# A change to a kernel

A Trainium2 kernel in raw Bass. Each change is traced through the code before it is run; then its result is given, and at the end why.

## The inputs

From the reference program:

~~~python
D_MODEL = 1024
BATCH = 1
SEQ = 512
DEPTH = 1
CHUNK = 64
Q_BLOCK = 128
ROPE_THETA = 10000.0
EPS = 1e-6
GN_EPS = 1e-5
NEG_BIG = -1e30
A_HEADS = 8
A_HEAD_DIM = 64
IDX_HEADS = 8
IDX_DIM = 64
TOPK_MAX = 256
A_WIDTH = A_HEADS * A_HEAD_DIM
R_HEADS = 4
R_QK_DIM = 128
R_V_DIM = 256
R_WIDTH = R_HEADS * R_V_DIM
D_FF = 2816
PLE_DIM = 256
IN_SPLITS = (
    A_HEADS * A_HEAD_DIM,
    A_HEAD_DIM,
    A_HEAD_DIM,
    IDX_HEADS * IDX_DIM,
    IDX_DIM,
    IDX_HEADS,
    R_HEADS * R_QK_DIM,
    R_HEADS * R_QK_DIM,
    R_HEADS * R_V_DIM,
    R_HEADS * R_V_DIM,
    D_MODEL,
    D_MODEL,
)
IN_WIDTH = sum(IN_SPLITS)
N_MIXERS = 4
NORM_EPS = 1e-6
GLA_HEADS = 4
GLA_DK = D_MODEL // 2
GLA_DV = D_MODEL
GLA_RANK = 16
GLA_TAU = 16.0
GLA_CHUNK = 64
GLA_IN = 2 * GLA_DK + 2 * GLA_DV + GLA_RANK
RWKV_HEAD = 64
RWKV_HEADS = D_MODEL // RWKV_HEAD
RWKV_DECAY_RANK = 64
RWKV_A_RANK = 64
RWKV_GATE_RANK = 128
RWKV_GN_EPS = 64e-5
RWKV_SHIFT_MIXES = 6
SB_HEADS = 16
def setup_inputs(seed=0):
    out = dict(first_inputs(seed))
    for name, value in second_inputs(seed + 1).items():
        if name != "x":
            out[name + "_2"] = value
    return out
def setup_inputs(seed=0):
    import zlib
    import numpy as np
    out = dict(_drawn_inputs(seed))
    spreads = {}
    factors = {'ffn1_norm': 3.48,
     'ret_gn': 4.979,
     'ffn2_norm': 3.613,
     'ple_norm': 31.231,
     'l0_gla_out_norm_2': 5.097,
     'l0_norm2_2': 4.155,
     'l0_ffn_conv_b_2': 4.284,
     'final_norm_2': 8.376}
    for name, (base, spread) in spreads.items():
        noise = np.random.default_rng([zlib.crc32(name.encode()), seed]).standard_normal(out[name].shape)
        drawn = base * np.exp(spread * noise) if base else spread * noise
        out[name] = jnp.asarray(drawn.astype(out[name].dtype))
    for name, factor in factors.items():
        out[name] = (out[name] * factor).astype(out[name].dtype)
    return out
~~~

## The kernel

This version passes the check below. Parts that the changes do not touch are left out, as marked.

~~~python
from contextlib import ExitStack
import numpy as np
import concourse.bass as bass
from concourse import mybir
F32 = mybir.dt.float32
F32R = mybir.dt.float32r
I32 = mybir.dt.int32
ALU = mybir.AluOpType
ACT = mybir.ActivationFunctionType
AX_X = mybir.AxisListType.X
P = 128
S = 512
NT = S // P
D = 1024
KD = D // P
FF = 2816
KF = FF // P
CHUNK = 64
TOPK = min(256, S // 4)
TOPK_STEPS = 8
A_HEADS, A_DIM = 8, 64
AVW = A_DIM + A_HEADS
R_HEADS, R_QK, R_V = 4, 128, 256
G_HEADS, G_DK, G_DV, G_RANK, G_TAU = 4, 128, 256, 16, 16.0
PLE = 256
NORM_EPS, GN_EPS = 1e-6, 1e-5
NEG_BIG = -1e30
SCORE_MAX = 3.0e38
TAKEN = -3.0e38
RING = 4
BANKS = 4
SLAB = 8 * P
DOWN_SLABS = 3
DOWN_LAST = (KF - 2 * 8) * P
TWO_PI = 2.0 * np.pi
PI_A = 6.28125
PI_B = float(np.float32(np.floor((TWO_PI - PI_A) * 2 ** 21) / 2 ** 21))
PI_C = float(np.float32(TWO_PI - PI_A - PI_B))
PI_MAX = 3.1415925
VECTORS = [("ffn1_norm", KD), ("mix_norm", KD), ("ret_gn", KD), ("ffn2_norm", KD), ("ple_norm", KD),
           ("final_norm", KD), ("l0_norm1", KD), ("gla_out_norm", KD), ("l0_norm2", KD), ("final_norm_2", KD),
           ("b_alpha", 4), ("conv_w0", 2 * KF), ("conv_w1", 2 * KF), ("conv_w2", 2 * KF), ("conv_b", 2 * KF)]
COL = {name: sum(n for _, n in VECTORS[:i]) for i, (name, _) in enumerate(VECTORS)}
NCOLS = sum(n for _, n in VECTORS)
C_ID, C_MASK, C_INV_A, C_INV_R, C_SGN_A, C_SGN_R, NCONST = 0, P, P + CHUNK, P + CHUNK + 1, P + CHUNK + 2, P + CHUNK + 3, P + CHUNK + 4
MIX = [("rg", 0, 0),
# ... lines 47 to 90 left out
PLE_STEPS = [("pgate", 0), ("pgate", 1), ("pproj", 0), ("pproj", 1)] + [("pgate", m) for m in range(2, KD)]
GLA = [("alow",), ("gv", 0), ("alpha",), ("gk", 0), ("cum",), ("gq", 0), ("gpre", 0), ("gv", 1), ("gsc", 0),
# ... lines 93 to 99 left out
PROJECTS = {"avw": (1, 1), "rv": (2, 2), "rg": (1, 1), "kk": (1, 1), "iq": (1, 1), "rq": (1, 1), "rk": (1, 1),
# ... lines 101 to 103 left out
GATES = ("rg", "ga", "gb", "pgate", "gr")
ROPE = ("kk", "iq", "aq", "rq", "rk")
class Plan:
    def __init__(self):
        self.slabs = self.tiles = self.mids = 0
        self.release = []
        self.width = []
        self.first = {}
    def up(self, name):
        self.first[name] = (self.slabs, self.tiles)
        for _ in range(2 * KF):
            self.tiles += 1
            self.release.append(("tile", self.tiles))
            self.width.append(SLAB)
        self.slabs += 2 * KF
    def down(self, name):
        self.first[name] = (self.slabs, self.tiles)
        for _ in range(KD):
            self.tiles += 1
            for s in range(DOWN_SLABS - 1):
                self.mids += 1
                self.release.append(("mid", self.mids))
                self.width.append(SLAB)
            self.release.append(("tile", self.tiles))
            self.width.append(DOWN_LAST)
        self.slabs += KD * DOWN_SLABS
    def steps(self, name, steps):
        self.first[name] = (self.slabs, self.tiles)
        for step in steps:
            slabs, tiles = PROJECTS.get(step[0], (0, 0))
            self.first[step] = (self.slabs, self.tiles)
            self.tiles += tiles
            for _ in range(slabs):
                self.release.append(("tile", self.tiles))
                self.width.append({"avw": KD * AVW, "alow": KD * G_RANK}.get(step[0], SLAB))
            self.slabs += slabs
def layer_program(nc, A, out):
    plan = Plan()
# ... lines 142 to 150 left out
    N = plan.slabs
    with ExitStack() as ctx:
        def sb(name, shape, dt=F32, on=ctx):
            return on.enter_context(nc.sbuf_tensor(name, shape, dt))
        def sem(name):
            return ctx.enter_context(nc.semaphore(name))
# ... lines 157 to 162 left out
        tmp = sb("tmp", [P, 6, S])
        side = sb("side", [P, 2, S])
        ssum = sb("ssum", [P, S])
        rstd = sb("rstd", [P, S])
        ones = sb("ones", [P, P])
        cols = sb("cols", [P, NCOLS])
# ... lines 169 to 172 left out
        gate_t, up_t, sq = tmp[:, 0:2, :], tmp[:, 2:4, :], tmp[:, 4:6, :]
# ... lines 174 to 182 left out
            hid_hi = sb("hid_hi", [P, KF, S], F32R, region)
            hid_lo = sb("hid_lo", [P, KF, S], F32R, region)
# ... lines 185 to 191 left out
                bias = sb("bias", [P, NT * (NT + 1) // 2 * P], F32, inner)
# ... lines 193 to 230 left out
        acc = ctx.enter_context(nc.psum_tensor("acc", [P, BANKS, S], F32))
        aux = ctx.enter_context(nc.psum_tensor("aux", [P, 4, S], F32))
# ... lines 233 to 238 left out
        ple_loaded = sem("ple_loaded")
        out_stored = sem("out_stored")
        consts_set = sem("consts_set")
        hi_ready = sem("hi_ready")
        lo_ready = sem("lo_ready")
        slab_used = sem("slab_used")
        tile_done = sem("tile_done")
        tile_freed = sem("tile_freed")
        u_hi_ready = sem("u_hi_ready")
        u_ready = sem("u_ready")
        sq_ready = sem("sq_ready")
        sq_added = sem("sq_added")
        stat_done = sem("stat_done")
        ms2_ready = sem("ms2_ready")
        root_ready = sem("root_ready")
        rstd_ready = sem("rstd_ready")
        dve_step = sem("dve_step")
        gate_act = sem("gate_act")
        prod_ready = sem("prod_ready")
        prod_hi = sem("prod_hi")
        hid_ready = sem("hid_ready")
        conv_step = sem("conv_step")
        conv_done = sem("conv_done")
        angle_ready = sem("angle_ready")
        table_ready = sem("table_ready")
        swapped = [sem("swapped0"), sem("swapped1")]
        rotated = sem("rotated")
        rope_ready = sem("rope_ready")
        keys_copied = sem("keys_copied")
        avt_done = sem("avt_done")
        avt_ready = sem("avt_ready")
        idx_scored = sem("idx_scored")
        idx_relu = sem("idx_relu")
        idx_added = sem("idx_added")
        lg_done = sem("lg_done")
        lg_read = sem("lg_read")
        neg_ready = sem("neg_ready")
        exp_done = sem("exp_done")
        p_ready = sem("p_ready")
        pt_done = sem("pt_done")
        pt_ready = sem("pt_ready")
        mean_ready = sem("mean_ready")
        rv_ready = sem("rv_ready")
# ... lines 282 to 310 left out
        SQ = [0, 8, 16, 24, 32, 48, 56, 64]
        rope_steps = [s for s in MIX if s[0] in ROPE]
        gate_steps = [s[1:] if s[0] == "gate" else s for s in MIX + PLE_STEPS + GLA if s[0] in ("rg", "gate", "pgate", "gr")]
        split_steps = []
        for s in MIX:
            if s[0] == "rlo":
                split_steps += [(s, 0), (s, 1)]
            elif s[0] in ("attend", "mg"):
                split_steps += [(s, 0)]
        split_steps += [(("gt", c), 0) for c in range(KD)]
        made_steps = [s for s in split_steps if s[0][0] != "attend"]
        lo_steps = [s for s in split_steps if s[0][0] != "rlo"]
        index_units = {b: A_HEADS * i for i, b in enumerate((3, 2, 1))}
        logit_steps = [s for s in MIX if s[0] == "logits"]
        attend_steps = [s for s in MIX if s[0] == "attend"]
        pt_base = {}
        for s in attend_steps:
            pt_base[s] = sum(2 * (t[1] + 1) for t in attend_steps[:attend_steps.index(s)])
        FFNS = 3
        def nth(steps, step):
            return steps.index(step)
        def gates_before(step):
            before = {"rg": 1, "ga": 1, "gb": 1, "pgate": 2, "gr": 2}[step[0]]
            return before * KF + nth(gate_steps, step)
        z_gate = tmp.rearrange("p a b -> p (a b)")[:, 2 * S:3 * S + 2]
        z_up = tmp.rearrange("p a b -> p (a b)")[:, 3 * S + 2:4 * S + 4]
        TABLES = [(C_INV_A, 0.25, cos_a, None), (C_INV_A, 0.0, sin_a, C_SGN_A),
                  (C_INV_R, 0.25, up_t[:, 0, :], None), (C_INV_R, 0.0, up_t[:, 1, :], C_SGN_R)]
        GATES_FFN = [0, KF + nth(gate_steps, ("pgate", 0)), 2 * KF + len(gate_steps)]
        bias_at = {0: 0, 1: P, 2: 3 * P, 3: 6 * P}
        wts_at = {0: 0, 1: 4 * P, 2: 7 * P, 3: 9 * P}
        probs_at = {3: 0, 0: 8 * S, 2: 0, 1: 6 * S}
        def probs_of(b, hd):
            n = (b + 1) * P
            return probs[:, probs_at[b] + hd * n:probs_at[b] + (hd + 1) * n]
        def state_bank(c):
            at = (c // 2) % 2 * G_DV
            return aux[:, c // 4 * 2 + c % 2, at:at + G_DV]
        def blk(b):
            return slice(b * P, (b + 1) * P)
        def load_count(n):
            return 16 * (n // RING + 1)
        block = ctx.enter_context(nc.Block())
        @block.sync
        def _(sp):
            def load(n, src):
                if n >= RING:
                    sp.wait_ge(lo_ready, n - RING + 1)
                sp.dma_start(w_raw[:, n % RING, 0:plan.width[n]], src).then_inc(raw_loaded[n % RING], 16)
            def load_up(name, w, first=0):
                n0 = plan.first[name][0]
                with sp.Fori(first // RING, 2 * KF // RING) as i:
                    for j in range(RING):
                        sp.wait_ge(lo_ready, i * RING + (n0 + j - RING + 1))
                        sp.dma_start(w_raw[:, (n0 + j) % RING, :], w[i * RING + j]).then_inc(raw_loaded[(n0 + j) % RING], 16)
            def load_down(name, w):
                n0 = plan.first[name][0]
                with sp.Fori(0, 2) as i:
                    for j in range(4 * DOWN_SLABS):
                        width, at = plan.width[n0 + j], (j % DOWN_SLABS) * SLAB
                        sp.wait_ge(lo_ready, i * (4 * DOWN_SLABS) + (n0 + j - RING + 1))
                        sp.dma_start(w_raw[:, (n0 + j) % RING, 0:width],
                                     w[i * 4 + j // DOWN_SLABS][:, at:at + width]).then_inc(raw_loaded[(n0 + j) % RING], 16)
            load(0, A["w_up1"][0])
            sp.dma_start(cols[:, :], A["vectors"]).then_inc(vec_loaded, 16)
            for c in range(KD):
                sp.dma_start(h[:, c, :], A["xT"][c]).then_inc(x_loaded[c], 16)
# ... lines 378 to 387 left out
            def load_mix(upto):
                while loaded[0] < min(upto, mix_end):
                    n = loaded[0]
                    load(n, A["w_avw"] if n == avw else A["w_mix"][n - mix0 - (n > avw)])
                    loaded[0] += 1
            load_mix(mix0 + 3)
            sp.wait_ge(tile_done, plan.first["mix"][1])
            sp.dma_start(dec[:, :], A["decay"][0]).then_inc(dec_loaded, 16)
            for step in MIX:
                n, t = plan.first[step]
                load_mix(n + 6)
                if step[0] in ROPE:
# ... lines 400 to 402 left out
                    for g in range(P // half):
                        to, of = g * half, (g ^ 1) * half
                        sp.dma_start(up_t[to:to + half, z % 2, :], gate_t[of:of + half, z % 2, :]).then_inc(swapped[z % 2], 16)
                if step == ("rot", "kk"):
                    sp.wait_ge(rope_ready, 1)
# ... lines 408 to 416 left out
            for n in range(ple0, ple0 + 4):
                load(n, A["w_ple"][n - ple0])
            sp.wait_ge(tile_done, plan.first["ple"][1])
            sp.dma_start(p_raw[:, :, :], A["pT"]).then_inc(ple_loaded, 16)
            for n in range(ple0 + 4, plan.first["gla"][0]):
# ... lines 422 to 437 left out
        def _(pool):
# ... lines 439 to 441 left out
            def lo_part(slot, width, count):
                pool.wait_ge(hi_ready, count)
                pool.tensor_tensor(w_lo[:, slot, 0:width], w_raw[:, slot, 0:width], w_hi[:, slot, 0:width].bitcast(F32),
                                   ALU.subtract).then_inc(lo_ready, 1)
            def lo_run(n0, n1):
                rounds = (n1 - n0) // RING
                if rounds:
                    with pool.Fori(0, rounds) as i:
                        for j in range(RING):
                            lo_part((n0 + j) % RING, SLAB, i * RING + (n0 + j + 1))
                for n in range(n0 + rounds * RING, n1):
                    lo_part(n % RING, SLAB, n + 1)
            def lo_down(n0):
                with pool.Fori(0, 2) as i:
                    for j in range(4 * DOWN_SLABS):
                        lo_part((n0 + j) % RING, plan.width[n0 + j], i * (4 * DOWN_SLABS) + (n0 + j + 1))
            def rotate(of):
# ... lines 459 to 468 left out
                pool.tensor_tensor(dst, x, cos, ALU.mult)
                pool.wait_ge(swapped[z % 2], 16 * sum(2 if s[0] in ("rq", "rk") else 4 for s in rope_steps[z % 2:z + 1:2]))
                pool.tensor_tensor(y, y, sin, ALU.mult).then_inc(rotated, 1)
                pool.wait_ge(rotated, z + 1)
                pool.tensor_tensor(dst, dst, y, ALU.add).then_inc(rope_ready, 1)
            def at(name):
                return plan.first[name][0]
# ... lines 476 to 478 left out
            for step in MIX:
# ... lines 480 to 483 left out
                if step[0] == "rv":
                    for i in range(2):
                        pool.wait_ge(mean_ready, 2 * step[1] + i + 1)
                        part, mean = rv[:, step[1] % 2, 2 * i:2 * i + 2, :], v_mean[:, 4 * (step[1] % 2) + 2 * i:4 * (step[1] % 2) + 2 * i + 2]
                        pool.tensor_tensor(part, part, mean.unsqueeze(2).to_broadcast([P, 2, R_V]), ALU.add).then_inc(rv_ready, 1)
                if step[0] == "rlo":
                    for half in range(2):
                        pool.wait_ge(split_hi, nth(split_steps, (step, half)) + 1)
                        c = 2 * step[1] + half
                        pool.tensor_tensor(yr_lo[:, c, :], y_sq[:, half, :], yr_hi[:, c, :].bitcast(F32), ALU.subtract).then_inc(yr_ready, 1)
                if step[0] == "rot":
                    rotate(step[1:])
# ... lines 496 to 502 left out
        def _(act):
            done = [0]
            def hi_part(slot, width, count, used):
                act.wait_ge(raw_loaded[slot], count)
                if used is not None:
                    act.wait_ge(used[0], used[1])
                act.activation(w_hi[:, slot, 0:width], w_raw[:, slot, 0:width], ACT.Copy).then_inc(hi_ready, 1)
            def split_slabs(upto):
                while done[0] < min(upto, N):
                    n = done[0]
                    used = None
                    if n >= RING:
                        kind, count = plan.release[n - RING]
                        used = (tile_done if kind == "tile" else slab_used, count)
                    hi_part(n % RING, plan.width[n], load_count(n), used)
                    done[0] += 1
            def norm_chunk(k, c, gain, tile=None):
                if tile is not None:
                    act.wait_ge(tile_freed, tile + 1)
                if gain is not None:
                    act.activation(u_hi[:, c, :], h[:, c, :], ACT.Copy, scale=gain).then_inc(u_hi_ready, 1)
                e = SQ[k] + c
                if e >= 2:
                    act.wait_ge(sq_added, e - 1)
                act.activation(sq[:, e % 2, :], h[:, c, :], ACT.Square).then_inc(sq_ready, 1)
            def root(k):
                act.wait_ge(stat_done, k + 1)
                act.activation(sq[:, 1, :], aux[:, 0, :], ACT.Sqrt, bias=eps[:, 0:1], scale=1.0 / D).then_inc(root_ready, 1)
            def ffn_up(f, name, conv=False):
                n0, t0 = plan.first[name]
                def pair(b, i2, i4, split_a, split_b):
                    if conv:
                        split_a()
                        act.wait_ge(conv_done, i4 + (2 * b + 1))
                        act.activation(tmp[:, 0, :], tmp[:, 0, :], ACT.Silu).then_inc(gate_act, 1)
                    else:
                        split_a()
                        act.wait_ge(tile_freed, i4 + (t0 + 2 * b + 1))
                        act.activation(gate_t[:, b, :], gate_t[:, b, :], ACT.Silu).then_inc(gate_act, 1)
                    act.wait_ge(prod_ready, i2 + (f * KF + b + 1))
                    src = tmp[:, 1, :] if conv else up_t[:, b, :]
                    act.activation(hid_hi[:, i2 + b, :], src, ACT.Copy).then_inc(prod_hi, 1)
                    split_b()
                rounds = KF // 2
                with act.Fori(0, rounds - 1) as i:
                    for b in range(2):
                        def ahead(j):
                            n = n0 + RING + j
                            hi_part(n % RING, SLAB, i * 16 + load_count(n), (tile_done, i * 4 + (t0 + j + 1)))
                        pair(b, i * 2, i * 4, lambda: ahead(2 * b), lambda: ahead(2 * b + 1))
                done[0] = n0 + 4 * rounds
                for b in range(2):
                    p = 2 * (rounds - 1) + b
                    pair(b, 2 * (rounds - 1), 4 * (rounds - 1), lambda: split_slabs(n0 + 2 * p + 5), lambda: split_slabs(n0 + 2 * p + 6))
            def ffn_down(name, k, gain):
                n0, t0 = plan.first[name]
                for m in range(KD):
                    if m < KD - 1:
                        split_slabs(n0 + DOWN_SLABS * (m + 1) + RING)
                    norm_chunk(k, m, gain(m), t0 + m)
                    if m == KD - 1:
                        split_slabs(n0 + DOWN_SLABS * (m + 1) + RING)
                    if name == "down1" and 1 <= m <= len(TABLES):
                        table(m - 1)
            def table(i):
                dst, scale = TABLES[i][2:]
                act.wait_ge(angle_ready, i + 1)
                act.activation(dst, gate_t[:, 1, :], ACT.Sin, scale=1.0 if scale is None else consts[:, scale:scale + 1]).then_inc(table_ready, 1)
            def split_to_hi(step, half, dst, src):
                act.wait_ge(split_in, nth(made_steps, (step, half)) + 1)
                act.activation(dst, src, ACT.Copy).then_inc(split_hi, 1)
            def col(name, c):
                return cols[:, COL[name] + c:COL[name] + c + 1]
            split_slabs(1)
            act.wait_ge(vec_loaded, 16)
            for c in range(KD):
                act.wait_ge(x_loaded[c], 16)
                act.activation(u_hi[:, c, :], h[:, c, :], ACT.Copy, scale=col("ffn1_norm", c)).then_inc(u_hi_ready, 1)
            split_slabs(2)
            for c in range(KD):
# ... lines 583 to 587 left out
            ffn_up(0, "up1")
            act.wait_ge(hid_ready, KF)
            act.dma_start(gate_t[:, 0, :].bitcast(I32), A["positions"]).then_inc(pos_loaded, 16)
            ffn_down("down1", 1, lambda m: col("mix_norm", m))
            act.wait_ge(stat_done, 2)
            act.activation(small[:, 0:NT], aux[:, 1, 0:NT], ACT.Sqrt, bias=eps[:, 0:1], scale=1.0 / D)
            act.activation(sq[:, 1, :], aux[:, 0, :], ACT.Sqrt, bias=eps[:, 0:1], scale=1.0 / D).then_inc(root_ready, 1)
            for step in MIX:
                kind = step[0]
# ... lines 597 to 599 left out
                if kind == "rg":
                    buf = srg[:, step[1] % 2, step[2], :]
                    act.wait_ge(tile_freed, t + 1)
                    act.activation(buf, buf, ACT.Silu).then_inc(gate_act, 1)
                elif kind == "gate":
                    buf = up_t[:, 0 if step[1] == "ga" else 1, :]
                    act.wait_ge(tile_freed, plan.first[step[1:]][1] + 1)
                    act.activation(buf, buf, ACT.Sigmoid).then_inc(gate_act, 1)
                elif kind == "index":
                    nk = (step[1] + 1) * P
                    for hd in range(2 * step[2], 2 * step[2] + 2):
                        j = index_units[step[1]] + hd
                        act.wait_ge(idx_scored, j + 1)
                        if j >= 2:
                            act.wait_ge(idx_added, j - 1)
                        act.activation(sq[:, j % 2, 0:nk], aux[:, 2 + j % 2, 0:nk], ACT.Relu, scale=A_DIM ** -0.5).then_inc(idx_relu, 1)
                elif kind == "rsq":
                    act.wait_ge(ry_done, step[1] + 1)
# ... lines 618 to 633 left out
                elif kind == "attend":
                    b = step[1]
                    for g in range(2 * (b + 1)):
                        gg = pt_base[step] + g
                        act.wait_ge(pt_done, gg + 1)
                        act.activation(pt[:, gg % 2, :], aux[:, gg % 2, :], ACT.Copy).then_inc(pt_ready, 1)
                    act.wait_ge(tile_freed, t + 1)
                    act.activation(ya_hi[:, :, blk(b)], tmp[:, 0, :].rearrange("p (c q) -> p c q", c=4), ACT.Copy).then_inc(split_hi, 1)
                elif kind == "mg":
                    split_to_hi(step, 0, mg_hi[:, step[1], :], gate_t[:, step[1] % 2, :])
# ... lines 644 to 650 left out
            for c in range(2):
                act.activation(p_hi[:, c, :], p_raw[:, c, :], ACT.Copy).then_inc(p_split, 1)
            root(7)
            def gla_squares(m):
                act.wait_ge(h_updated, m + 1)
                for e, scale in ((0, 1.0), (1, col("final_norm", m))):
                    act.wait_ge(sq_added, SQ[4] + 2 * m + e - 1)
                    act.activation(sq[:, e, :], h[:, m, :], ACT.Square, scale=scale).then_inc(sq_ready, 1)
            def gla_hi(c):
                act.wait_ge(h_updated, c + 1)
                act.activation(u_hi[:, c, :], h[:, c, :], ACT.Copy, scale=small[:, 48 + c:49 + c]).then_inc(u_hi_ready, 1)
            for step in PLE_STEPS:
                n, t = plan.first[step]
                if step[0] == "pgate":
                    m = step[1]
                    if m == KD - 1:
                        act.wait_ge(tile_done, t + 1)
                        for c in range(3):
                            gla_hi(c)
                    split_slabs(n + PROJECTS["pgate"][0] + RING)
                    act.wait_ge(tile_freed, t + 1)
                    act.activation(gate_t[:, m % 2, :], gate_t[:, m % 2, :], ACT.Sigmoid).then_inc(gate_act, 1)
                    if 2 <= m < KD - 1:
                        gla_squares(m)
# ... lines 675 to 685 left out
            for step in GLA:
# ... lines 687 to 690 left out
                if kind == "alpha":
                    for c in range(G_HEADS):
                        act.wait_ge(tile_freed, t + c + 1)
                        act.activation(tmp[:, c, :], gcum[:, c, :], ACT.Abs).then_inc(al_ln, 1)
                    for c in range(G_HEADS):
                        act.wait_ge(al_ln, c + 1)
                        act.activation(tmp[:, c, :], tmp[:, c, :], ACT.Exp, scale=-1.0).then_inc(al_ln, 1)
                    for c in range(G_HEADS):
                        act.wait_ge(al_ln, G_HEADS + c + 1)
                        act.activation(tmp[:, c, :], tmp[:, c, :], ACT.Ln, bias=ones[:, 0:1]).then_inc(al_ln, 1)
                elif kind == "gpre":
                    r = step[1]
                    act.wait_ge(al_ready, G_HEADS)
                    if r:
                        act.wait_ge(gst_ready, 7 * r)
                    act.activation(gate_t[:, 0, :], gcum[:, r, :], ACT.Exp, scale=1.0 / G_TAU).then_inc(ge_ready, 1)
                    act.activation(gate_t[:, 1, :], gcum[:, r, :], ACT.Exp, scale=-1.0 / G_TAU).then_inc(ge_ready, 1)
                    act.wait_ge(gd_ready, r + 1)
                    act.activation(up_t[:, 0, :], up_t[:, 0, :], ACT.Exp, scale=1.0 / G_TAU).then_inc(ge_ready, 1)
                elif kind == "gsc":
                    r = step[1]
                    act.wait_ge(gke_done, r + 1)
                    if r:
                        act.wait_ge(gkv_done, 7 * r)
                    act.activation(gket[:, :, :], aux[:, 3, :].rearrange("p (a b) -> p a b", a=NT), ACT.Copy).then_inc(gke_ready, 1)
                elif kind == "gout":
                    r = step[1]
                    for tt in range(NT):
                        act.wait_ge(tile_freed, t + tt // 2 + 1)
                        if NT * r + tt >= 2:
                            act.wait_ge(go_sq, NT * r + tt - 1)
                        act.activation(sq[:, tt % 2, 0:G_DV], go[:, r, tt, :], ACT.Square,
                                       accum_out=head_sq[:, NT * r + tt:NT * r + tt + 1]).then_inc(go_sq, 1)
                    act.wait_ge(go_sq, NT * (r + 1))
                    act.activation(head_root[:, NT * r:NT * (r + 1)], head_sq[:, NT * r:NT * (r + 1)], ACT.Sqrt,
                                   bias=eps[:, 0:1], scale=1.0 / G_DV).then_inc(root_ready, 1)
                elif kind == "gr":
                    act.wait_ge(tile_freed, t + 1)
                    act.activation(gkq[:, step[1] % 2, :], gkq[:, step[1] % 2, :], ACT.Silu).then_inc(gate_act, 1)
                elif kind == "gt":
                    split_to_hi(step, 0, gy_hi[:, step[1], :], up_t[:, step[1] % 2, :])
                elif kind == "gwout":
                    norm_chunk(5, step[1], col("l0_norm2", step[1]), t)
                split_slabs(n + PROJECTS.get(kind, (0, 0))[0] + RING)
            root(9)
            ffn_up(2, "up3", conv=True)
            ffn_down("down3", 6, lambda m: None)
            root(10)
        @block.vector
        def _(dve):
            step_no = [0]
            def link(ins):
                step_no[0] += 1
                ins.then_inc(dve_step, 1)
                dve.wait_ge(dve_step, step_no[0])
            def col(name, c):
                return cols[:, COL[name] + c:COL[name] + c + 1]
            def norm_chunk(k, c, gain):
                if gain is not None:
                    u_lo_chunk(k, c, gain)
                e = SQ[k] + c
                dve.wait_ge(sq_ready, e + 1)
                add_squares(ssum, e, c == 0)
            def u_lo_chunk(k, c, gain):
                dve.wait_ge(u_hi_ready, KD * k + c + 1)
                dve.scalar_tensor_tensor(u_lo[:, c, :], h[:, c, :], gain, u_hi[:, c, :].bitcast(F32),
                                         ALU.mult, ALU.subtract).then_inc(u_ready, 1)
            def add_squares(total, e, first):
                if first:
                    dve.tensor_copy(total[:, :], sq[:, e % 2, :]).then_inc(sq_added, 1)
                else:
                    dve.wait_ge(sq_added, e)
                    dve.tensor_tensor(total[:, :], total[:, :], sq[:, e % 2, :], ALU.add).then_inc(sq_added, 1)
            def inverse_root(dst, ms, scale, epsilon, x, root):
                link(dve.tensor_scalar(x, ms, scale, epsilon, ALU.mult, ALU.add))
                return newton(dst, x, root)
            def newton(dst, x, root):
                link(dve.reciprocal(root, root))
                link(dve.tensor_tensor(x, x, root, ALU.mult))
                link(dve.tensor_tensor(x, x, root, ALU.mult))
                link(dve.tensor_scalar(x, x, -0.5, 1.5, ALU.mult, ALU.add))
                return dve.tensor_tensor(dst, x, root, ALU.mult)
            def rstd_of_norm(roots, count):
                dve.wait_ge(root_ready, roots)
                inverse_root(rstd[:, :], aux[:, 0, :], 1.0 / D, NORM_EPS, sq[:, 0, :], sq[:, 1, :]).then_inc(rstd_ready, 1)
                dve.wait_ge(rstd_ready, count)
            def ffn_up(f, name):
                t0 = plan.first[name][1]
                with dve.Fori(0, KF // 2) as i:
                    for b in range(2):
                        dve.wait_ge(tile_done, i * 4 + (t0 + 2 * b + 1))
                        dve.tensor_tensor(gate_t[:, b, :], acc[:, (t0 + 2 * b) % BANKS, :], rstd[:, :], ALU.mult).then_inc(tile_freed, 1)
                        dve.wait_ge(tile_done, i * 4 + (t0 + 2 * b + 2))
                        dve.tensor_tensor(up_t[:, b, :], acc[:, (t0 + 2 * b + 1) % BANKS, :], rstd[:, :], ALU.mult).then_inc(tile_freed, 1)
                        dve.wait_ge(gate_act, i * 2 + (GATES_FFN[f] + b + 1))
                        dve.wait_ge(tile_freed, i * 4 + (t0 + 2 * b + 2))
                        dve.tensor_tensor(up_t[:, b, :], gate_t[:, b, :], up_t[:, b, :], ALU.mult).then_inc(prod_ready, 1)
                        dve.wait_ge(prod_hi, i * 2 + (f * KF + b + 1))
                        dve.tensor_tensor(hid_lo[:, i * 2 + b, :], up_t[:, b, :], hid_hi[:, i * 2 + b, :].bitcast(F32),
                                          ALU.subtract).then_inc(hid_ready, 1)
            def conv_up(f, name):
                t0 = plan.first[name][1]
                dve.memset(z_gate[:, 0:2], 0.0)
                dve.memset(z_up[:, 0:2], 0.0)
                def conv_col(name, i2, b, off):
                    return cols[:, bass.ds(i2 + (COL[name] + off + b), 1)]
                with dve.Fori(0, KF // 2) as i:
                    for b in range(2):
                        for part, z in enumerate((z_gate, z_up)):
                            c = 2 * b + part
                            dve.wait_ge(tile_done, i * 4 + (t0 + c + 1))
                            dve.tensor_tensor(z[:, 2:2 + S], acc[:, (t0 + c) % BANKS, :], rstd[:, :], ALU.mult).then_inc(tile_freed, 1)
                            dve.wait_ge(tile_freed, i * 4 + (t0 + c + 1))
                            dve.tensor_scalar(tmp[:, part, :], z[:, 2:2 + S], conv_col("conv_w2", i * 2, b, part * KF),
                                              conv_col("conv_b", i * 2, b, part * KF), ALU.mult, ALU.add).then_inc(conv_step, 1)
                            dve.wait_ge(conv_step, i * 8 + (2 * c + 1))
                            dve.scalar_tensor_tensor(tmp[:, part, :], z[:, 1:1 + S], conv_col("conv_w1", i * 2, b, part * KF),
                                                     tmp[:, part, :], ALU.mult, ALU.add).then_inc(conv_step, 1)
                            dve.wait_ge(conv_step, i * 8 + (2 * c + 2))
                            dve.scalar_tensor_tensor(tmp[:, part, :], z[:, 0:S], conv_col("conv_w0", i * 2, b, part * KF),
                                                     tmp[:, part, :], ALU.mult, ALU.add).then_inc(conv_done, 1)
                        dve.wait_ge(gate_act, i * 2 + (GATES_FFN[f] + b + 1))
                        dve.wait_ge(conv_done, i * 4 + (2 * b + 2))
                        dve.tensor_tensor(tmp[:, 1, :], tmp[:, 0, :], tmp[:, 1, :], ALU.mult).then_inc(prod_ready, 1)
                        dve.wait_ge(prod_hi, i * 2 + (f * KF + b + 1))
                        dve.tensor_tensor(hid_lo[:, i * 2 + b, :], tmp[:, 1, :], hid_hi[:, i * 2 + b, :].bitcast(F32),
                                          ALU.subtract).then_inc(hid_ready, 1)
            def table(i):
                inv, quarter = TABLES[i][:2]
                angle, turns = gate_t[:, 1, :], rstd[:, :]
                if i == 0:
                    dve.wait_ge(pos_loaded, 16)
                    dve.wait_ge(consts_loaded, 16)
                else:
                    dve.wait_ge(table_ready, i)
                link(dve.tensor_scalar(angle, gate_t[:, 0, :].bitcast(I32), consts[:, inv:inv + 1], None, ALU.mult))
                link(dve.tensor_scalar(turns.bitcast(I32), angle, 1.0 / TWO_PI, quarter, ALU.mult, ALU.add))
                link(dve.tensor_copy(turns, turns.bitcast(I32)))
                for part in (PI_A, PI_B, PI_C):
                    link(dve.scalar_tensor_tensor(angle, turns, -part, angle, ALU.mult, ALU.add))
                link(dve.tensor_scalar(angle, angle, quarter * TWO_PI, PI_MAX, ALU.add, ALU.min))
                dve.tensor_scalar(angle, angle, -PI_MAX, None, ALU.max).then_inc(angle_ready, 1)
            def ffn_down(name, k, gain, half):
                t0 = plan.first[name][1]
                for m in range(KD):
                    dve.wait_ge(tile_done, t0 + m + 1)
                    dve.scalar_tensor_tensor(h[:, m, :], acc[:, (t0 + m) % BANKS, :], half, h[:, m, :],
                                             ALU.mult, ALU.add).then_inc(tile_freed, 1)
                    norm_chunk(k, m, gain(m))
                    if name == "down1" and m < len(TABLES):
                        table(m)
            def lo_part(step, half, dst, src, hi):
                dve.wait_ge(split_hi, nth(split_steps, (step, half)) + 1)
                dve.tensor_tensor(dst, src, hi.bitcast(F32), ALU.subtract).then_inc(split_ready, 1)
            dve.wait_ge(vec_loaded, 16)
            for c in range(KD):
# ... lines 847 to 857 left out
            for step in MIX:
# ... lines 859 to 861 left out
                if kind in PROJECTS:
                    dve.wait_ge(tile_done, t + 1)
                if kind == "avw":
                    dve.tensor_tensor(y_sq[0:AVW, 0, :], bank[0:AVW, :], rstd[0:AVW, :], ALU.mult).then_inc(tile_freed, 1)
                elif kind == "avt":
                    dve.wait_ge(avt_done, 1)
# ... lines 868 to 870 left out
                elif kind == "rv":
                    v = rv[:, step[1] % 2, :, :]
                    for i in range(2):
                        dve.wait_ge(tile_done, t + i + 1)
                        part = v[:, 2 * i:2 * i + 2, :]
                        dve.tensor_tensor(part, acc[:, (t + i) % BANKS, :].rearrange("p (a b) -> p a b", a=2),
# ... lines 877 to 881 left out
                elif kind in ("rg", "ga", "gb"):
                    buf = {"rg": lambda: srg[:, step[1] % 2, step[2], :], "ga": lambda: up_t[:, 0, :], "gb": lambda: up_t[:, 1, :]}[kind]()
                    if step in (("gb", 0), ("ga", 0)):
                        dve.wait_ge(rope_ready, len(rope_steps) - (kind == "gb"))
                    dve.tensor_tensor(buf, bank, rstd[:, :], ALU.mult).then_inc(tile_freed, 1)
                elif kind in ROPE:
                    z = nth(rope_steps, step)
                    if z >= 2:
                        dve.wait_ge(rope_ready, z - 1)
                    dve.tensor_tensor(gate_t[:, z % 2, :], bank, rstd[:, :], ALU.mult).then_inc(tile_freed, 1)
                elif kind == "index":
                    b = step[1]
# ... lines 894 to 1000 left out
            def ple_add(m):
                dve.wait_ge(gate_act, gates_before(("pgate", m)) + 1)
                link(dve.tensor_tensor(gate_t[:, m % 2, :], gate_t[:, m % 2, :], proj[:, m, :], ALU.mult))
                dve.tensor_tensor(h[:, m, :], h[:, m, :], gate_t[:, m % 2, :], ALU.add).then_inc(h_updated, 1)
            def gla_lo(c):
                dve.wait_ge(u_hi_ready, KD * 4 + c + 1)
                dve.scalar_tensor_tensor(u_lo[:, c, :], h[:, c, :], small[:, 48 + c:49 + c], u_hi[:, c, :].bitcast(F32),
                                         ALU.mult, ALU.subtract).then_inc(u_ready, 1)
            def ple_squares(m):
                for e, total in ((0, ssum), (1, ssum2)):
                    dve.wait_ge(sq_ready, SQ[4] + 2 * m + e + 1)
                    add_squares(total, SQ[4] + 2 * m + e, m == 0)
# ... lines 1013 to 1151 left out
        def _(pe):
            free_when = {}
            def claim(bank):
                if bank in free_when:
                    pe.wait_ge(*free_when[bank])
            def slabs_ready(n):
                pe.wait_ge(lo_ready, n + 1)
            def free_bank(t):
                if t >= BANKS:
                    pe.wait_ge(tile_freed, t - BANKS + 1)
                return acc[:, t % BANKS, :]
            def mm3(o, w, x_hi, x_lo, first, last):
                slot, columns = w
                pe.matmul(o, w_lo[:, slot, columns], x_hi, start=first, stop=False)
                pe.matmul(o, w_hi[:, slot, columns], x_lo, start=False, stop=False)
                return pe.matmul(o, w_hi[:, slot, columns], x_hi, start=False, stop=last)
# ... lines 1168 to 1182 left out
            def fm_tile(t, blocks, x_hi, x_lo, ready=None):
                o = free_bank(t)
                seen = None
                for k, (n, b) in enumerate(blocks):
                    if n != seen:
                        slabs_ready(n)
                        seen = n
                    if ready is not None:
                        pe.wait_ge(*ready(k))
                    last = mm3(o, (n % RING, blk(b)), x_hi[:, k, :], x_lo[:, k, :], k == 0, k == len(blocks) - 1)
                last.then_inc(tile_done, 1)
# ... lines 1194 to 1206 left out
            def ffn_up(k, name):
                n0, t0 = plan.first[name]
                for j in range(RING):
                    fm_tile(t0 + j, [(n0 + j, b) for b in range(KD)], u_hi, u_lo, (lambda c: (u_ready, KD * k + c + 1)) if j == 0 else None)
                    if j == (1 if k == 0 else 0):
                        sums(k)
                with pe.Fori(1, 2 * KF // RING) as i:
                    for j in range(RING):
                        pe.wait_ge(lo_ready, i * RING + (n0 + j + 1))
                        pe.wait_ge(tile_freed, i * RING + (t0 + j - BANKS + 1))
                        for b in range(KD):
                            last = mm3(acc[:, (t0 + j) % BANKS, :], ((n0 + j) % RING, blk(b)), u_hi[:, b, :], u_lo[:, b, :], b == 0, b == KD - 1)
                        last.then_inc(tile_done, 1)
            def ffn_down(f, name):
                n0, t0 = plan.first[name]
                with pe.Fori(0, 2) as i:
                    for m in range(4):
                        o = acc[:, (t0 + m) % BANKS, :]
                        pe.wait_ge(tile_freed, i * 4 + (t0 + m - BANKS + 1))
                        for k in range(KF):
                            j = DOWN_SLABS * m + k // 8
                            if k % 8 == 0:
                                pe.wait_ge(lo_ready, i * (4 * DOWN_SLABS) + (n0 + j + 1))
                            if k == 0 or k >= KF - 4:
                                pe.wait_ge(hid_ready, HIDDEN[f] - KF + max(k + 1, KF - 4))
                            last = mm3(o, ((n0 + j) % RING, blk(k % 8)), hid_hi[:, k, :], hid_lo[:, k, :], k == 0, k == KF - 1)
                            if k % 8 == 7:
                                last.then_inc(slab_used, 1)
                        last.then_inc(tile_done, 1)
            HIDDEN = [KF, 2 * KF, 3 * KF + 2]
# ... lines 1237 to 1316 left out
                    def turn(g):
                        parity, kt = groups[g]
                        claim((base + g) % 2)
                        if parity == 0 and kt == 0:
                            pe.wait_ge(p_ready, A_HEADS * (nth(attend_steps, step) + 1))
                        for i in range(4):
                            last = pe.transpose(aux[:, (base + g) % 2, blk(i)], probs_of(b, 2 * i + parity)[:, blk(kt)], ident)
                        last.then_inc(pt_done, 1)
                        free_when[(base + g) % 2] = (pt_ready, base + g + 1)
# ... lines 1326 to 1433 left out
def _blocks(w):
    k, m = w.shape
    return w.reshape(k // P, P, m // P, P).transpose(2, 1, 0, 3).reshape(m // P, P, k)
def _moving(w):
    k, m = w.shape
    return w.reshape(k // P, P, m).transpose(1, 0, 2).reshape(P, k // P * m)
def _pairs(a, b):
    return np.stack([_blocks(a), _blocks(b)], 1).reshape(-1, P, a.shape[0])
def _halves(w):
    return _moving(w).reshape(P, 2, SLAB).transpose(1, 0, 2)
# ... lines 1444 to 1458 left out
def kernel(**inputs):
# ... lines 1460 to 1497 left out
    up3 = a["l0_ffn_w_up_2"]
    def columns(v):
        return v.reshape(-1, P).T
    conv = a["l0_ffn_conv_w_2"]
# ... lines 1502 to 1528 left out
    for name, v in arrays.items():
        v = np.ascontiguousarray(v)
        feeds[f"in_{name}"] = v
        A[name] = nc.dram_tensor(f"in_{name}", v.shape, mybir.dt.from_np(v.dtype), kind="ExternalInput").ap()
    out = nc.dram_tensor("out_xT", (KD, P, S), F32, kind="ExternalOutput").ap()
# ... lines 1534 to 1537 left out
~~~

## The check

Each version is built for the chip and then run in the instruction-level simulator with its race detector on. The run must end, and the outputs must be finite and agree with the reference within bounds. A version can fail by a data race, a semaphore race, a deadlock, NaN or inf, wrong values, a read of memory that it has not written, or a refusal by the build. The simulator fills memory that was never written with NaN and refuses most reads of bytes that still belong to an earlier tile.

## Change 1, to the kernel above

~~~diff
--- before.py
+++ after.py
@@ -257,6 +257,7 @@
         prod_ready = sem("prod_ready")
         prod_hi = sem("prod_hi")
         hid_ready = sem("hid_ready")
+        conv_tap = sem("conv_tap")
         conv_step = sem("conv_step")
         conv_done = sem("conv_done")
         angle_ready = sem("angle_ready")
@@ -332,8 +333,10 @@
         def gates_before(step):
             before = {"rg": 1, "ga": 1, "gb": 1, "pgate": 2, "gr": 2}[step[0]]
             return before * KF + nth(gate_steps, step)
-        z_gate = tmp.rearrange("p a b -> p (a b)")[:, 2 * S:3 * S + 2]
-        z_up = tmp.rearrange("p a b -> p (a b)")[:, 3 * S + 2:4 * S + 4]
+        tmp_flat = tmp.rearrange("p a b -> p (a b)")
+        z_gate, z_up = tmp_flat[:, 0:S + 2], tmp_flat[:, S + 2:2 * S + 4]
+        y_gate = [tmp_flat[:, 2 * S + 4:3 * S + 4], tmp_flat[:, 3 * S + 4:4 * S + 4]]
+        y_up, conv_v = tmp_flat[:, 4 * S + 4:5 * S + 4], side[:, 0, :]
         TABLES = [(C_INV_A, 0.25, cos_a, None), (C_INV_A, 0.0, sin_a, C_SGN_A),
                   (C_INV_R, 0.25, up_t[:, 0, :], None), (C_INV_R, 0.0, up_t[:, 1, :], C_SGN_R)]
         GATES_FFN = [0, KF + nth(gate_steps, ("pgate", 0)), 2 * KF + len(gate_steps)]
@@ -528,20 +531,14 @@
             def root(k):
                 act.wait_ge(stat_done, k + 1)
                 act.activation(sq[:, 1, :], aux[:, 0, :], ACT.Sqrt, bias=eps[:, 0:1], scale=1.0 / D).then_inc(root_ready, 1)
-            def ffn_up(f, name, conv=False):
+            def ffn_up(f, name):
                 n0, t0 = plan.first[name]
                 def pair(b, i2, i4, split_a, split_b):
-                    if conv:
-                        split_a()
-                        act.wait_ge(conv_done, i4 + (2 * b + 1))
-                        act.activation(tmp[:, 0, :], tmp[:, 0, :], ACT.Silu).then_inc(gate_act, 1)
-                    else:
-                        split_a()
-                        act.wait_ge(tile_freed, i4 + (t0 + 2 * b + 1))
-                        act.activation(gate_t[:, b, :], gate_t[:, b, :], ACT.Silu).then_inc(gate_act, 1)
+                    split_a()
+                    act.wait_ge(tile_freed, i4 + (t0 + 2 * b + 1))
+                    act.activation(gate_t[:, b, :], gate_t[:, b, :], ACT.Silu).then_inc(gate_act, 1)
                     act.wait_ge(prod_ready, i2 + (f * KF + b + 1))
-                    src = tmp[:, 1, :] if conv else up_t[:, b, :]
-                    act.activation(hid_hi[:, i2 + b, :], src, ACT.Copy).then_inc(prod_hi, 1)
+                    act.activation(hid_hi[:, i2 + b, :], up_t[:, b, :], ACT.Copy).then_inc(prod_hi, 1)
                     split_b()
                 rounds = KF // 2
                 with act.Fori(0, rounds - 1) as i:
@@ -554,6 +551,39 @@
                 for b in range(2):
                     p = 2 * (rounds - 1) + b
                     pair(b, 2 * (rounds - 1), 4 * (rounds - 1), lambda: split_slabs(n0 + 2 * p + 5), lambda: split_slabs(n0 + 2 * p + 6))
+            def conv_up(f, name):
+                n0, t0 = plan.first[name]
+                def conv_col(vector, i2, p, part):
+                    return cols[:, bass.ds(i2 + (COL[vector] + part * KF + p), 1)]
+                def last_tap(part, dst, i2, p):
+                    act.wait_ge(tile_freed, i2 * 2 + (t0 + 2 * p + part + 1))
+                    act.activation(dst, (z_gate, z_up)[part][:, 2:2 + S], ACT.Identity, scale=conv_col("conv_w2", i2, p, part),
+                                   bias=conv_col("conv_b", i2, p, part)).then_inc(conv_tap, 1)
+                def hidden_hi(i2, p):
+                    act.wait_ge(prod_ready, i2 + (f * KF + p + 1))
+                    act.activation(hid_hi[:, i2 + p, :], conv_v, ACT.Copy).then_inc(prod_hi, 1)
+                def gate(i2, p):
+                    act.wait_ge(conv_done, i2 * 2 + (2 * p + 1))
+                    act.activation(y_gate[p % 2], y_gate[p % 2], ACT.Silu).then_inc(gate_act, 1)
+                def pair(i2, p, split_a, split_b, first=False):
+                    last_tap(0, y_gate[p % 2], i2, p)
+                    split_a()
+                    if not first:
+                        hidden_hi(i2, p - 1)
+                    last_tap(1, y_up, i2, p)
+                    split_b()
+                    gate(i2, p)
+                pair(0, 0, lambda: split_slabs(n0 + RING + 1), lambda: split_slabs(n0 + RING + 2), True)
+                rounds = KF // 2 - 1
+                with act.Fori(0, rounds) as i:
+                    for p in (1, 2):
+                        def ahead(j):
+                            n = n0 + RING + j
+                            hi_part(n % RING, SLAB, i * 16 + load_count(n), (tile_done, i * 4 + (t0 + j + 1)))
+                        pair(i * 2, p, lambda: ahead(2 * p), lambda: ahead(2 * p + 1))
+                done[0] = n0 + RING + 2 * (2 * rounds + 1)
+                pair(0, KF - 1, lambda: split_slabs(n0 + RING + 2 * KF - 1), lambda: split_slabs(n0 + RING + 2 * KF))
+                hidden_hi(0, KF - 1)
             def ffn_down(name, k, gain):
                 n0, t0 = plan.first[name]
                 for m in range(KD):
@@ -733,7 +763,7 @@
                     norm_chunk(5, step[1], col("l0_norm2", step[1]), t)
                 split_slabs(n + PROJECTS.get(kind, (0, 0))[0] + RING)
             root(9)
-            ffn_up(2, "up3", conv=True)
+            conv_up(2, "up3")
             ffn_down("down3", 6, lambda m: None)
             root(10)
         @block.vector
@@ -792,29 +822,46 @@
                 t0 = plan.first[name][1]
                 dve.memset(z_gate[:, 0:2], 0.0)
                 dve.memset(z_up[:, 0:2], 0.0)
-                def conv_col(name, i2, b, off):
-                    return cols[:, bass.ds(i2 + (COL[name] + off + b), 1)]
-                with dve.Fori(0, KF // 2) as i:
-                    for b in range(2):
-                        for part, z in enumerate((z_gate, z_up)):
-                            c = 2 * b + part
-                            dve.wait_ge(tile_done, i * 4 + (t0 + c + 1))
-                            dve.tensor_tensor(z[:, 2:2 + S], acc[:, (t0 + c) % BANKS, :], rstd[:, :], ALU.mult).then_inc(tile_freed, 1)
-                            dve.wait_ge(tile_freed, i * 4 + (t0 + c + 1))
-                            dve.tensor_scalar(tmp[:, part, :], z[:, 2:2 + S], conv_col("conv_w2", i * 2, b, part * KF),
-                                              conv_col("conv_b", i * 2, b, part * KF), ALU.mult, ALU.add).then_inc(conv_step, 1)
-                            dve.wait_ge(conv_step, i * 8 + (2 * c + 1))
-                            dve.scalar_tensor_tensor(tmp[:, part, :], z[:, 1:1 + S], conv_col("conv_w1", i * 2, b, part * KF),
-                                                     tmp[:, part, :], ALU.mult, ALU.add).then_inc(conv_step, 1)
-                            dve.wait_ge(conv_step, i * 8 + (2 * c + 2))
-                            dve.scalar_tensor_tensor(tmp[:, part, :], z[:, 0:S], conv_col("conv_w0", i * 2, b, part * KF),
-                                                     tmp[:, part, :], ALU.mult, ALU.add).then_inc(conv_done, 1)
-                        dve.wait_ge(gate_act, i * 2 + (GATES_FFN[f] + b + 1))
-                        dve.wait_ge(conv_done, i * 4 + (2 * b + 2))
-                        dve.tensor_tensor(tmp[:, 1, :], tmp[:, 0, :], tmp[:, 1, :], ALU.mult).then_inc(prod_ready, 1)
-                        dve.wait_ge(prod_hi, i * 2 + (f * KF + b + 1))
-                        dve.tensor_tensor(hid_lo[:, i * 2 + b, :], tmp[:, 1, :], hid_hi[:, i * 2 + b, :].bitcast(F32),
-                                          ALU.subtract).then_inc(hid_ready, 1)
+                def conv_col(vector, i2, p, part):
+                    return cols[:, bass.ds(i2 + (COL[vector] + part * KF + p), 1)]
+                def evict(part, i2, p):
+                    c = 2 * p + part
+                    dve.wait_ge(tile_done, i2 * 2 + (t0 + c + 1))
+                    if p:
+                        dve.wait_ge(conv_done, i2 * 2 + (c - 1))
+                    dve.tensor_tensor((z_gate, z_up)[part][:, 2:2 + S], acc[:, (t0 + c) % BANKS, :], rstd[:, :], ALU.mult).then_inc(tile_freed, 1)
+                def taps(part, y, i2, p):
+                    z, c = (z_gate, z_up)[part], 2 * p + part
+                    dve.wait_ge(conv_tap, i2 * 2 + (c + 1))
+                    dve.scalar_tensor_tensor(y, z[:, 1:1 + S], conv_col("conv_w1", i2, p, part), y, ALU.mult, ALU.add).then_inc(conv_step, 1)
+                    dve.wait_ge(conv_step, i2 * 2 + (c + 1))
+                    dve.scalar_tensor_tensor(y, z[:, 0:S], conv_col("conv_w0", i2, p, part), y, ALU.mult, ALU.add).then_inc(conv_done, 1)
+                def product(i2, p):
+                    dve.wait_ge(gate_act, i2 + (GATES_FFN[f] + p + 1))
+                    dve.wait_ge(conv_done, i2 * 2 + (2 * p + 2))
+                    if p:
+                        dve.wait_ge(hid_ready, i2 + (2 * KF + 2 + p))
+                    dve.tensor_tensor(conv_v, y_gate[p % 2], y_up, ALU.mult).then_inc(prod_ready, 1)
+                def hidden_lo(i2, p):
+                    dve.wait_ge(prod_hi, i2 + (f * KF + p + 1))
+                    dve.tensor_tensor(hid_lo[:, i2 + p, :], conv_v, hid_hi[:, i2 + p, :].bitcast(F32), ALU.subtract).then_inc(hid_ready, 1)
+                def pair(i2, p):
+                    evict(0, i2, p)
+                    taps(1, y_up, i2, p - 1)
+                    product(i2, p - 1)
+                    evict(1, i2, p)
+                    taps(0, y_gate[p % 2], i2, p)
+                    hidden_lo(i2, p - 1)
+                evict(0, 0, 0)
+                evict(1, 0, 0)
+                taps(0, y_gate[0], 0, 0)
+                with dve.Fori(0, KF // 2 - 1) as i:
+                    for p in (1, 2):
+                        pair(i * 2, p)
+                pair(0, KF - 1)
+                taps(1, y_up, 0, KF - 1)
+                product(0, KF - 1)
+                hidden_lo(0, KF - 1)
             def table(i):
                 inv, quarter = TABLES[i][:2]
                 angle, turns = gate_t[:, 1, :], rstd[:, :]
~~~

### Trace

1. The hunks, in order.
- A new semaphore `conv_tap`.
- Views: `z_gate`, `z_up` move to flat columns 0..513 and 514..1027 of `tmp`. New are `y_gate[0]` 1028..1539, `y_gate[1]` 1540..2051, `y_up` 2052..2563, and `conv_v = side[:, 0, :]`.
- ScalarE `ffn_up` loses its `conv` branch.
- ScalarE gains `conv_up` (`last_tap`, `hidden_hi`, `gate`, `pair`), touching `tile_freed`, `conv_tap`, `prod_ready`, `prod_hi`, `conv_done`, `gate_act` and the slab splits.
- The call becomes `conv_up(2, "up3")`.
- VectorE `conv_up` is rewritten as `evict`, `taps`, `product`, `hidden_lo`, skewed by one pair.

2. Bounds and overlaps. `tmp` is 6·512 = 3072 flat columns, and the last new column is 2563. The five views are disjoint: `z_gate[:, 2:2+S]` ends at 513, `z_up` starts at 514 with data at 516..1027, and the y views follow. However, `sq` is columns 2048..3071, so `y_gate[1]` lies partly (2048..2051) and `y_up` wholly in `sq`. That overlap needs an order at both ends of the phase.

3. Entry to the phase. Does ScalarE's first `y_up` write hit `sq` while it is in use? `root(9)` writes `sq[:, 1, :]`, and VectorE reads both halves in `inverse_root`, then executes `dve.wait_ge(rstd_ready, count)` in `rstd_of_norm`. The evictions that use `rstd` come later. ScalarE writes `y_up` only after `tile_freed >= t0+2`. VectorE is strict FIFO, as the Trainium skill's PSUM page states, so that increment follows the `sq` reads. The call site of `conv_up` on VectorE is left out; the two-column memsets now fall in `gate_t`, whose last GLA users are partly left out too.

4. Exit. `down3` squares overwrite `sq`. Before them ScalarE runs `hidden_hi(0, KF - 1)`, which waits `prod_ready >= 3*KF`, the completion of the last product that reads `y_gate[1]` and `y_up`. Closed by that wait.

5. Count order for pair p, with c = 2p+part. VectorE issues taps as g0, then u0, g1, u1, and so on to g21, u21. The increments of `conv_step` and `conv_done` therefore number c+1, matching `conv_step >= c+1`. ScalarE issues `last_tap(0,p)`, `last_tap(1,p)`, so `conv_tap` also numbers c+1. `evict` goes g then u, and `tile_freed >= t0+c+1` matches. With i2 = 2i the offset `i2*2` is 4i, the right step for two pairs. Each of these counters has increments from one engine only.

6. Reuse of z. `evict(0,p)` waits `conv_done >= 2p-1`, which is g of p−1; `evict(1,p)` waits 2p, which is u of p−1. At p=1 these are 1 and 2; on the last pair, 41 and 42. ScalarE's read of z was already seen by VectorE through `conv_tap` in those taps. The zero columns 0 and 1 are written before `evict(0,0,0)`, and the first taps wait for `conv_tap`, which itself follows that eviction.

7. Reuse of y. `y_up` is rewritten by `last_tap(1,p)`, and before it ScalarE ran `hidden_hi(p-1)`, waiting for the product of p−1. `y_gate[p % 2]` was last read by the product of p−2, awaited in pair p−1. The loop uses p = 1, 2 with i2 even, so parity stays right on trips 0, 5 and 9 (pairs 1,2; 11,12; 19,20). Pair 21 uses `y_gate[1]`. In the product, `conv_done >= 2p+2` covers `y_up` and `gate_act` covers the Silu.

8. The literal test in `product`: `if p:` inside the loop sees p−1 = 0 for the first pair of every trip, so on trip 5, pair 10's product gets no `hid_ready` wait. Does it overwrite `conv_v` while pair 9's `hidden_lo` still reads it? Between them on VectorE stand `evict(0)` and `taps(1)`. The latter's first instruction increments `conv_step`, and `dve.wait_ge(conv_step, i2 * 2 + (c + 1))` needs it complete. It is queued after `hidden_lo` in a strict FIFO, so that read has ended; the product's own `conv_done` wait repeats this. ScalarE's read of `conv_v` is ordered by `prod_hi` inside `hidden_lo`. The missing wait is redundant.

9. The analogous test in `evict` sees p of 1 or 2 in the loop, and 0 only in the prologue, so its wait is never dropped wrongly.

10. Deadlock. In pair p, `evict(0,p)` needs only PE and older taps. `taps(1,p-1)` needs `last_tap(1,p-1)`, which ScalarE issued mid pair p−1. `product(p-1)` needs `gate(p-1)`, which needs g of p−1, already done. ScalarE's `last_tap(0,p)` needs `evict(0,p)`; `hidden_hi(p-1)` needs the product; `last_tap(1,p)` needs `evict(1,p)`, which VectorE issues before `taps(0,p)` and `hidden_lo(p-1)`. `gate(p)` then needs `taps(0,p)`, which needs only `last_tap(0,p)`. No cycle appears. At the drain, `taps(1, y_up, 0, 21)` needs `last_tap(1,21)`, issued before the final `split_b`.

11. Slab feed. The first pair splits n0+4 and n0+5. In the loop j = 2..5, so trip 9 reaches j = 41, slab n0+45. `done[0]` = n0+4+42 = n0+46. The last pair splits n0+46 and n0+47. Slabs n0+44 and n0+45 are the first two slabs of down3, both SLAB wide; n0+46 has `DOWN_LAST` and goes through `split_slabs` with its planned width. `load_count(n)` plus 16 per trip fits RING 4, and `tile_done >= t0+j+1` is the release for n−4. PE's tile 2p+1 needs slab n0+2p+1, split by pair p−2 at latest, so no starvation follows.

12. hid counts. `HIDDEN` puts 2·KF+2 increments before this phase and 3·KF+2 after; `hidden_lo` adds 22. The `prod_hi` and `prod_ready` targets start from f·KF = 44, ending at 66.

13. Operands. `last_tap` is ScalarE SBUF to SBUF fp32 with `[P,1]` scale and bias; the Trainium skill's ScalarE page allows pointer operands for both and computes func(scale·in + bias), so Identity gives w2·z+b. It also reports identity as a filler function in every table set. `bass.ds` gets a plain integer in the peeled pairs; nothing printed forbids it. The value is the same convolution: w2 on z[2:], w1 on z[1:], w0 on z[0:].

14. `side[:, 0, :]` as `conv_v`: it is written by `product` before any read. Earlier users of `side` are in lines left out; no printed line shows one alive in this phase. SBUF gains nothing.

15. Weighing. Counts, parity and slots agree on first, middle and last trips. The riskiest access is the product's write of `conv_v` without its `hid_ready` wait, closed by the `conv_step` wait in `taps`. What remains is the hidden use of `side` and the `gate_t` columns at entry. The forecast is that the version passes.

Verdict before the run: it passes the check (chance of passing: 83 in 100).

### Result

The version passed the check. It also gave the right result on a Trainium2 chip.

## Why change 1 passed

A near version failed with a data race:

~~~text
RaceCondition: Single-core race (core 0)
WRITE(tmp) without proper synchronization with prior op READ(tmp) which is DVE instruction #1024, but this WRITE is only synchronized with DVE instructions through #1023.
[cut]
~~~

From that version to this one:

~~~diff
--- before.py
+++ after.py
@@ -828,4 +828,6 @@
                     c = 2 * p + part
                     dve.wait_ge(tile_done, i2 * 2 + (t0 + c + 1))
+                    if p:
+                        dve.wait_ge(conv_done, i2 * 2 + (c - 1))
                     dve.tensor_tensor((z_gate, z_up)[part][:, 2:2 + S], acc[:, (t0 + c) % BANKS, :], rstd[:, :], ALU.mult).then_inc(tile_freed, 1)
                 def taps(part, y, i2, p):
@@ -838,4 +840,6 @@
                     dve.wait_ge(gate_act, i2 + (GATES_FFN[f] + p + 1))
                     dve.wait_ge(conv_done, i2 * 2 + (2 * p + 2))
+                    if p:
+                        dve.wait_ge(hid_ready, i2 + (2 * KF + 2 + p))
                     dve.tensor_tensor(conv_v, y_gate[p % 2], y_up, ALU.mult).then_inc(prod_ready, 1)
                 def hidden_lo(i2, p):
~~~

The place most easily broken is the reuse of `z_gate`. `pair` opens with `evict(0, i2, p)`, which overwrites `z_gate[:, 2:2+S]`. Shortly before it, `taps(0, ...)` of the previous pair ends with an instruction that reads `z[:, 0:S]` and increments `conv_done`. Both are on VectorE, but queue order does not satisfy the checker here: the message names a DVE read as the prior op that the write is not synchronized with, and the repair adds its waits on VectorE.

In the near version `evict` waits only for `tile_done`, a TensorE count. The last VectorE order before the write is `conv_step`, raised by the first tap. That fits the message, synchronized through #1023 with the read at #1024: likely the two taps of `taps(0, y_gate[0], 0, 0)` followed by the first loop trip's `evict(0, ...)`. The message does not name the pair.

The line that holds is `dve.wait_ge(conv_done, i2 * 2 + (c - 1))`: 1 for the gate half of pair 1, 41 for pair 21, exactly the preceding gate tap's increment. For the up half it adds nothing, since `product` already waits for `conv_done` 2p.

The other added wait, on `hid_ready`, guards `conv_v`, which lies in `side`, not `tmp`. The `conv_done` wait in `product` already covers it.

The trace in hindsight. Step 6 decided it: the `conv_done` targets 2p−1 and 2p, recounted as 1 and 2 at pair 1 and 41 and 42 at pair 21, are the waits the near version lacked. It did not single out the gate half as the only one exposed, and step 15's weighing called the `conv_v` write the riskiest access, while the near version's race was on `tmp`. Step 8 holds: pair 10's product has no `hid_ready` wait, yet the conv waits order it after pair 9's `hidden_lo`, and the simulator accepted that. Steps 3 and 14 rested on left-out lines for `gate_t` and `side`, and step 13 on nothing printed forbidding a plain integer in `bass.ds`. The build, the checked run and the right chip result settle these for this version.

To carry over. When a change skews a two-tap loop on VectorE so that a buffer's next write comes soon after its last read on the same engine, check that the write waits for the count raised by the last reader or by a later compute instruction on VectorE (or follows an explicit drain), not only for the count of the tap before it.
